# A change to a kernel

A Trainium2 kernel in Tile for eight cores. Each change is traced through the code before it is run; then its result is given, and at the end why.

## The inputs

From the reference program:

~~~python
D_MODEL = 2048
BATCH = 1
SEQ = 256
DEPTH = 1
CHUNK = 64
SB_HEADS = 16
SB_HEAD_DIM = 64
SB_WIDTH = SB_HEADS * SB_HEAD_DIM
SB_QBLOCK = 128
SW_Q_HEADS = 16
SW_KV_HEADS = 2
SW_HEAD_DIM = 64
SW_GROUP = SW_Q_HEADS // SW_KV_HEADS
SW_WIDTH = SW_Q_HEADS * SW_HEAD_DIM
SW_KV_WIDTH = SW_KV_HEADS * SW_HEAD_DIM
SW_WINDOW = 128
SW_WINDOW_CHUNKS = SW_WINDOW // CHUNK
SW_BAND = SW_WINDOW_CHUNKS * CHUNK
MIX_WIDTH = SB_WIDTH + SW_WIDTH
IN_SPLITS = (SB_WIDTH, 2 * SB_WIDTH, 3 * SB_WIDTH, 3 * SB_WIDTH + SW_WIDTH,
             3 * SB_WIDTH + SW_WIDTH + SW_KV_WIDTH)
IN_COLS = 3 * SB_WIDTH + SW_WIDTH + 2 * SW_KV_WIDTH
REL_BUCKETS = 32
REL_MAX_DIST = 128
N_GROUPS = 4
EXPERTS_PER_GROUP = 8
N_EXPERTS = N_GROUPS * EXPERTS_PER_GROUP
TOP_K_IN_GROUP = 2
D_EXPERT = 512
DEEPNORM_ALPHA = (2.0 * DEPTH) ** 0.25
DEEPNORM_BETA = (8.0 * DEPTH) ** -0.25
NORM_EPS = 1e-5
NEG_INF = -1e30
kernel_name = "hymba_stickbreak_swa_sink_hmoe_deepnorm"
def setup_float32(seed: int = 0) -> dict:
    key = jax.random.key(0)
    ks = jax.random.split(key, 20)
    f32 = jnp.float32
    nrm = lambda k, shape, s: jax.random.normal(k, shape, f32) * s
    beta = DEEPNORM_BETA
    col_scale = jnp.concatenate([
        jnp.ones((2 * SB_WIDTH,), f32), jnp.full((SB_WIDTH,), beta, f32),
        jnp.ones((SW_WIDTH + SW_KV_WIDTH,), f32), jnp.full((SW_KV_WIDTH,), beta, f32)])
    return {
        "x": nrm(ks[0], (BATCH, SEQ, D_MODEL), 1.0),
        "rel_bias": nrm(ks[1], (REL_BUCKETS, SW_Q_HEADS), 0.3),
        "w_in": nrm(ks[2], (DEPTH, D_MODEL, IN_COLS), D_MODEL ** -0.5) * col_scale,
        "sb_out_gain": 1.0 + nrm(ks[3], (DEPTH, SB_WIDTH), 0.02),
        "sw_out_gain": 1.0 + nrm(ks[4], (DEPTH, SW_WIDTH), 0.02),
        "sw_sinks": nrm(ks[5], (DEPTH, SW_Q_HEADS), 0.5),
        "w_out": nrm(ks[6], (DEPTH, MIX_WIDTH, D_MODEL), MIX_WIDTH ** -0.5 * beta),
        "ln1_g": 1.0 + nrm(ks[7], (DEPTH, D_MODEL), 0.02),
        "ln1_b": nrm(ks[8], (DEPTH, D_MODEL), 0.02),
        "w_router_group": nrm(ks[9], (DEPTH, D_MODEL, N_GROUPS), D_MODEL ** -0.5),
        "b_router_group": nrm(ks[10], (DEPTH, N_GROUPS), 0.01),
        "w_router_expert": nrm(ks[11], (DEPTH, D_MODEL, N_EXPERTS), D_MODEL ** -0.5),
        "b_router_expert": nrm(ks[12], (DEPTH, N_GROUPS, EXPERTS_PER_GROUP), 0.01),
        "w_exp_gate": nrm(ks[13], (DEPTH, N_EXPERTS, D_MODEL, D_EXPERT), D_MODEL ** -0.5),
        "w_exp_up": nrm(ks[14], (DEPTH, N_EXPERTS, D_MODEL, D_EXPERT), D_MODEL ** -0.5 * beta),
        "w_exp_down": nrm(ks[15], (DEPTH, N_EXPERTS, D_EXPERT, D_MODEL), D_EXPERT ** -0.5 * beta),
        "ln2_g": 1.0 + nrm(ks[16], (DEPTH, D_MODEL), 0.02),
        "ln2_b": nrm(ks[17], (DEPTH, D_MODEL), 0.02),
    }
def setup_float32(seed=0):
    import zlib
    import numpy as np
    out = dict(_drawn_inputs(seed))
    spreads = {}
    factors = {'sb_out_gain': 7.067,
     'sw_out_gain': 6.271,
     'sw_sinks': 8.0,
     'ln1_g': 2.679,
     'b_router_group': 8.0,
     'b_router_expert': 8.0,
     'ln2_g': 2.903,
     'ln2_b': 2.827}
    for name, (base, spread) in spreads.items():
        noise = np.random.default_rng([zlib.crc32(name.encode()), seed]).standard_normal(out[name].shape)
        drawn = base * np.exp(spread * noise) if base else spread * noise
        out[name] = __import__('jax').numpy.asarray(drawn.astype(out[name].dtype))
    for name, factor in factors.items():
        out[name] = (out[name] * factor).astype(out[name].dtype)
    return out
def setup_inputs():
    return {k: jnp.asarray(v).astype(jnp.bfloat16) for k, v in setup_float32(0).items()}
~~~

## The kernel

This version passes the check below. Lines that stand in the diff are not repeated here, as marked.

~~~python
import numpy as np
import ml_dtypes
import concourse.bass as bass
from concourse import mybir
BF = mybir.dt.bfloat16
F16 = mybir.dt.float16
F32 = mybir.dt.float32
AF = mybir.ActivationFunctionType
OP = mybir.AluOpType
AX = mybir.AxisListType
CORES = ("core_a", "core_b", "hbm")
GROUPS = [list(range(8))]
ALPHA = 2.0 ** 0.25
EPS = 1e-5
NEG = -1e30
C = 32
ET = mybir.EngineType
def input_shard_spec():
    return {
        "sb_out_gain": (None, CORES),
        "sw_out_gain": (None, CORES),
        "sw_sinks": (None, CORES),
        "rel_bias": (None, CORES),
        "w_out": (None, None, CORES),
        "w_exp_gate": (None, CORES, None, None),
        "w_exp_up": (None, CORES, None, None),
        "w_exp_down": (None, CORES, None, None),
    }
def _bucket(rel):
    half, max_exact = 16, 8
    ret = np.where(rel > 0, half, 0)
    n = np.abs(rel)
    nf = np.maximum(n, 1).astype(np.float32)
    large = max_exact + (
        np.log(nf / np.float32(max_exact)) / np.float32(np.log(128 / max_exact)) * np.float32(half - max_exact)
    ).astype(np.int32)
    large = np.minimum(large, half - 1)
    return ret + np.where(n < max_exact, n, large)
def _consts():
    k = np.arange(128)
    ident = np.eye(128)
    trip = (k[:, None] < k[None, :]).astype(np.float64)
    gsum = ((k[:, None] // 4) == (k[None, :] // 4)).astype(np.float64)
    iota1 = np.broadcast_to(np.arange(1, C + 1)[None, :], (128, C))
    oh = np.zeros((32, 192))
    r = np.arange(191) - 127
    oh[_bucket(r), np.arange(191)] = 1.0
    parts = dict(ident=ident, trip=trip, gsum=gsum, iota1=iota1)
    offs, cols, o = {}, [], 0
    for n, v in parts.items():
        offs[n] = (o, v.shape[1])
        cols.append(v)
        o += v.shape[1]
    return np.concatenate(cols, axis=1).astype(ml_dtypes.bfloat16), oh.astype(ml_dtypes.bfloat16), offs
def kernel(tc, ins, outs):
    nc = tc.nc
    out = outs[0]
    V, A, P, T, SP = nc.vector, nc.scalar, nc.gpsimd, nc.tensor, nc.sync
    arr, oh, offs = _consts()
    cdram = nc.inline_tensor(arr, name="kconsts")
    odram = nc.inline_tensor(oh, name="konehot")
    A.preload_act_table_set("natural_log_exp_and_others")
    pid = nc.partition_id()
    from contextlib import ExitStack
    with ExitStack() as st:
        cp = st.enter_context(tc.sbuf_pool(name="cp", bufs=1))
        sm = st.enter_context(tc.sbuf_pool(name="sm", bufs=1))
        wp = st.enter_context(tc.sbuf_pool(name="wp", bufs=7))
        pp = st.enter_context(tc.psum_pool(name="pp", bufs=8))
        dp = st.enter_context(tc.tile_pool(name="dp", bufs=1, space=bass.MemoryType.DRAM))
        def ps(shape, dt=F32):
            return pp.tile(shape, dt, name="ps")
        ct = cp.tile([128, arr.shape[1]], BF, name="ct")
        cv = {n: ct[:, o:o + w] for n, (o, w) in offs.items()}
        ident = cv["ident"]
        xx = wp.tile([128, 2, 4096], BF, name="w")
        x_nat = xx[:, 0, :].rearrange("p (t f) -> p t f", t=2)
        xT = xx[:, 1, :].rearrange("p (c f) -> p c f", c=16)
        w_q = wp.tile([128, 16, 512], BF, name="w")
        wk = wp.tile([128, 7168], BF, name="w")
        w_kv = wk[:, 0:4096].rearrange("p (c f) -> p c f", c=16)
        wkd = wk[:, 4096:6144].rearrange("p (c f) -> p c f", c=16)
        wvv = wk[:, 6144:7168].rearrange("p (c f) -> p c f", c=16)
        w_o = cp.tile([128, 16, 256], BF, name="w_o", tag="w_o")
        win = ins["w_in"]
        xin = ins["x"]
        stream = []
        def sdma(dst, src):
            i = SP.dma_start(out=dst, in_=src)
            if len(stream) >= 3:
                tc.add_manual_dep(
                    i.ins, stream[-3].ins.name,
                    mybir.DependencyInfo(mybir.DependencyClass.Sync, mybir.DependencyReason.DATA),
                    reason="bound the stream's depth",
                )
            stream.append(i)
            return i
        A.dma_start(out=ct[:], in_=cdram[:, :])
        for t in range(2):
            SP.dma_start(out=x_nat[:, t, :], in_=xin[0, t * 128:(t + 1) * 128, :])
        wsrc = win[0, :, bass.ds(pid * 512, 512)].rearrange("(j p) f -> p j f", p=128)
        for h in range(4):
            sdma(w_q[:, h * 4:(h + 1) * 4, :], wsrc[:, h * 4:(h + 1) * 4, :])
        ksrc = win[0, :, 4096:4352].rearrange("(j p) f -> p j f", p=128)
        for h in range(2):
            sdma(w_kv[:, h * 8:(h + 1) * 8, :], ksrc[:, h * 8:(h + 1) * 8, :])
        D = P.dma_start
        wrl = sm.tile([128, 2, 36], BF, name="wrl")
        D(out=wrl[:, :, 0:4],
          in_=ins["w_router_group"][0, bass.ds(pid * 256, 256), :].rearrange("(c p) e -> p c e", p=128))
        D(out=wrl[:, :, 4:36],
          in_=ins["w_router_expert"][0, bass.ds(pid * 256, 256), :].rearrange("(c p) e -> p c e", p=128))
        lnp = sm.tile([16, 512], BF, name="lnp")
        for k, nm in enumerate(("ln1_g", "ln1_b", "ln2_g", "ln2_b")):
            A.dma_start(out=lnp[k * 4:(k + 1) * 4, :], in_=ins[nm][0, :].rearrange("(q f) -> q f", q=4))
        ga16 = sm.tile([128, 2], BF, name="ga16")
        A.dma_start(out=ga16[:, 0:1], in_=ins["sb_out_gain"][0, :].unsqueeze(1))
        A.dma_start(out=ga16[:, 1:2], in_=ins["sw_out_gain"][0, :].unsqueeze(1))
        rb = sm.tile([32, 2], BF, name="rb")
        D(out=rb[:], in_=ins["rel_bias"][:, :])
        oh = sm.tile([32, 192], BF, name="oh")
        D(out=oh[:], in_=odram[:, :])
        sink16 = sm.tile([128, 2], BF, name="sink16")
        D(out=sink16[:], in_=ins["sw_sinks"][0, :].partition_broadcast(128))
        brc16 = sm.tile([72, 1], BF, name="brc16")
        P.memset(brc16[:], 0.0)
        D(out=brc16[36:40, :], in_=ins["b_router_group"][0, :].unsqueeze(1))
# ... lines 128 to 134 stand in the diff
                w = wp.tile([128, 16, 512], BF, name="w")
                src = ins[nm][0, e].rearrange("(j p) f -> p j f", p=128)
                for h in range(4):
                    sdma(w[:, h * 4:(h + 1) * 4, :], src[:, h * 4:(h + 1) * 4, :])
                wt[e, nm] = w
# ... lines 140 to 146 stand in the diff
                p = ps([128, 8, 128], BF)
                for c in range(8):
                    cc = h * 8 + c
                    T.transpose(p[:, c, :], x_nat[:, t, cc * 128:(cc + 1) * 128], ident)
                eng = V.tensor_copy if (t + h) % 2 == 0 else A.copy
                eng(xT[:, h * 8:(h + 1) * 8, t * 128:(t + 1) * 128], p[:])
        negones = sm.tile([128, 128], BF, name="negones")
        P.memset(negones[:], -1.0)
        onesb = sm.tile([128, 128], BF, name="onesb")
        P.memset(onesb[:], 1.0)
        trin = sm.tile([128, 128], BF, name="trin")
        P.tensor_tensor(trin[:], cv["trip"], negones[:], op=OP.add)
        addm = sm.tile([128, 3, 128], BF, name="addm")
        P.memset(addm[:, 1, :], 0.0)
        for b in (0, 2):
            P.tensor_scalar(addm[:, b, :], trin[:], -NEG, None, op0=OP.mult)
        gains = sm.tile([128, 2], F32, name="gains")
        P.tensor_copy(gains[:], ga16[:])
        sink = sm.tile([128, 2], F32, name="sink")
        P.tensor_copy(sink[:], sink16[:])
        p = ps([64, 2, 192])
        for h in range(2):
            T.matmul(p[:, h, :], rb[:, h:h + 1].to_broadcast([32, 64]), oh[:], start=True, stop=True)
        tv = sm.tile([64, 2, 192], BF, name="tv")
        V.tensor_copy(tv[:], p[:])
        tdr = dp.tile([64, 2, 192], BF, name="tdr")
        A.dma_start(out=tdr[:], in_=tv[:])
        bm = sm.tile([128, 2, 2, 128], BF, name="bm")
        tap = tdr[:].flatten()
        dsrc = bass.AP(tap.tensor, tap.offset + 63, [[383, 64], [192, 2], [1, 128]])
        A.dma_start(out=bm[64:128, :, 0, :], in_=dsrc)
        A.dma_start(out=bm[0:64, :, 1, :], in_=dsrc)
        P.tensor_copy(bm[64:128, :, 1, :], bm[64:128, :, 0, :])
        P.tensor_copy(bm[0:64, :, 0, 0:64], bm[0:64, :, 1, 64:128])
        P.memset(bm[0:64, :, 0, 64:128], NEG)
        p = ps([128, 4, 16], BF)
        for jj in range(4):
            T.transpose(p[:, jj, :], lnp[:, jj * 128:(jj + 1) * 128], ident[0:16, 0:16])
        gbT = sm.tile([128, 32], F32, name="gbT")
        V.tensor_copy(gbT[:].rearrange("p (k q j) -> p j k q", k=2, j=4), p[:, :, 0:8].rearrange("p j (k q) -> p j k q", k=2))
        g2 = sm.tile([128, 2, 512], BF, name="g2")
        sel16 = sm.tile([16, 2, 128], BF, name="sel16")
        for k in range(2):
            P.tensor_copy(sel16[:, k, :].rearrange("p (a q) -> p a q", q=4),
                          ident[0:16, (k + 2) * 4:(k + 3) * 4].unsqueeze(1).to_broadcast([16, 32, 4]))
        for k in range(2):
            p = ps([128, 512])
            T.matmul(p[:], sel16[:, k, :], lnp[:],
                     start=True, stop=True)
            A.copy(g2[:, k, :], p[:])
        gbl = sm.tile([128, 2, 2], F32, name="gbl")
        V.tensor_copy(gbl[:], gbT[:].rearrange("p (k c) -> p k c", k=2)[:, :, bass.ds(pid * 2, 2)])
        gwl = sm.tile([128, 2, 72], F32, name="gwl")
        for c in range(2):
            for k in range(2):
                P.tensor_scalar(gwl[:, c, k * 36:(k + 1) * 36], wrl[:, c, :], gbl[:, k, c:c + 1], None, op0=OP.mult)
        ones32 = sm.tile([128, 128], F32, name="ones32")
# ... lines 204 to 209 stand in the diff
        P.tensor_scalar(xa[:], xres[:], ALPHA, None, op0=OP.mult)
        kg = pid // 4
        ep = cp.tile([128, 2, 8, 256], F16, name="ep", tag="every1")
        p0, e0 = ep[:, 0], ep[:, 1]
        pg = [ps([128, 256]) for g in range(4)]
        for c in range(16):
            for g in range(4):
                T.matmul(pg[g][:], w_q[:, c, g * 128:(g + 1) * 128], xT[:, c, :], start=c == 0, stop=c == 15)
        for g in range(4):
            dst = p0[:, g:8:4, :]
            (V.tensor_copy if g % 2 == 0 else A.copy)(dst, pg[g][:].unsqueeze(1).to_broadcast([128, 2, 256]))
        with tc.collective(replica_groups=GROUPS, shared_outs=[e0], sems=1) as cc:
            (recv,) = cc.sems
            inc = cc.remote_dma_broadcast_einops(e0, p0, remote_sem=recv, rearrange="R P S F -> S P R F")
            cc.wait_inc(recv, inc, acquire=[e0])
        P.tensor_copy(wkd[:, :, 0:64], w_kv[:, :, bass.ds(kg * 64, 64)])
        P.tensor_copy(wkd[:, :, 64:128], w_kv[:, :, bass.ds(kg * 64, 64)])
        P.tensor_copy(wvv[:], w_kv[:, :, bass.ds(kg * 64 + 128, 64)])
        p = ps([128, 256])
        for c in range(16):
            T.matmul(p[:], wkd[:, c, :], xT[:, c, :], start=c == 0, stop=c == 15)
        kb = sm.tile([128, 256], F16, name="kb")
        A.copy(kb[:], p[:])
        vb = sm.tile([128, 3, 64], F16, name="vb")
        p = ps([128, 3, 64])
        for k, t0 in enumerate((0, 128, 64)):
            for c in range(16):
                T.matmul(p[:, k, :], xT[:, c, t0:t0 + 128], wvv[:, c, :], start=c == 0, stop=c == 15)
        V.tensor_copy(vb[:], p[:])
        qa = sm.tile([128, 256], F16, name="qa")
        ka = sm.tile([128, 256], F16, name="ka")
        vT = sm.tile([128, 256], F16, name="vT")
        qb = sm.tile([128, 256], F16, name="qb")
        A.mul(qa[:].unsqueeze(1), e0[:, bass.ds(kg, 1), :], 0.125)
        V.tensor_copy(ka[:].unsqueeze(1), e0[:, bass.ds(kg + 2, 1), :])
        A.mul(qb[:].unsqueeze(1), e0[:, bass.ds(kg + 6, 1), :], 0.125)
        V.tensor_copy(vT[:].unsqueeze(1), e0[:, bass.ds(kg + 4, 1), :])
        id16 = sm.tile([128, 128], F16, name="id16")
        P.tensor_copy(id16[:], ident)
        p = ps([128, 2, 128], F16)
        for t in range(2):
# ... lines 251 to 334 stand in the diff
                T.matmul(p[:, t, k:k + 1], sq[:, k, t * 128:(t + 1) * 128], onesb[:, 0:1], start=True, stop=True)
        V.tensor_copy(stv, p[:].rearrange("p t k -> p (t k)"))
        every1f = cp.tile([128, 8, 261], F32, name="every1", tag="every1")
        every1 = every1f[:].bitcast(F16)
        with tc.collective(replica_groups=GROUPS, shared_outs=[every1f[:]], sems=1) as cc:
            (recv,) = cc.sems
            inc = cc.remote_dma_broadcast_einops(every1f[:], mine1f[:], remote_sem=recv, repeat="R p f -> S p R f")
            cc.wait_inc(recv, inc, acquire=[every1f[:]])
        ss5 = sm.tile([128, 5], F32, name="ss5")
        V.tensor_reduce(ss5[:], every1f[:, :, 256:261].rearrange("p r s -> p s r"), axis=AX.X, op=OP.add)
        ss = ss5[:, 0:4].rearrange("p (t k) -> p t k", t=2)
        rs = sm.tile([128, 2, 2], F32, name="rs")
        V.tensor_scalar(ss, ss, 1.0 / 1024, EPS, op0=OP.mult, op1=OP.add)
        A.activation(rs[:], ss, AF.Ln)
        A.activation(rs[:], rs[:], AF.Exp, scale=-0.5)
        mine2f = sm.tile([128, 2, 166], F32, name="mine2")
# ... lines 351 to 377 stand in the diff
        T.matmul(p[:], cc72[:].to_broadcast([72, 128]), id32[0:72, 0:72], start=True, stop=True)
        c12 = sm.tile([128, 72], F32, name="c12")
        V.tensor_copy(c12[:], p[:])
        every2f = cp.tile([128, 8, 332], F32, name="every2")
        with tc.collective(replica_groups=GROUPS, shared_outs=[every2f[:]], sems=1) as cc:
            (recv,) = cc.sems
            inc = cc.remote_dma_broadcast_einops(every2f[:], mine2f[:].rearrange("p t f -> p (t f)"), remote_sem=recv,
                                                 repeat="R p f -> S p R f")
            cc.wait_inc(recv, inc, acquire=[every2f[:]])
        e2f = every2f[:].rearrange("p r (t f) -> p r t f", t=2)
        e2 = every2f[:].bitcast(BF).rearrange("p r (t f) -> p r t f", t=2)
        stt = sm.tile([128, 2, 38], F32, name="stt")
        for t in range(2):
            V.tensor_reduce(stt[:, t, :], e2f[:, :, t, 128:166].rearrange("p r s -> p s r"), axis=AX.X, op=OP.add)
        mu = sm.tile([128, 2], F32, name="mu")
        V.tensor_scalar(mu[:], stt[:, :, 0], 1.0 / 2048, None, op0=OP.mult)
        var = sm.tile([128, 2], F32, name="var")
        V.tensor_mul(var[:], mu[:], mu[:])
        V.scalar_tensor_tensor(var[:], stt[:, :, 1], 1.0 / 2048, var[:], op0=OP.mult, op1=OP.subtract)
        V.tensor_scalar(var[:], var[:], EPS, None, op0=OP.add)
        rstd = sm.tile([128, 2], F32, name="rstd")
        A.activation(rstd[:], var[:], AF.Ln)
        A.activation(rstd[:], rstd[:], AF.Exp, scale=-0.5)
        nmr = sm.tile([128, 2], F32, name="nmr")
        V.scalar_tensor_tensor(nmr[:], mu[:], -1.0, rstd[:], op0=OP.mult, op1=OP.mult)
        z = cp.tile([128, 2, 2048], BF, name="z")
        for t in range(2):
            zz = z[:, t, :].rearrange("p (r f) -> p r f", r=8)
            if t == 0:
                A.activation(zz, e2[:, :, t, 0:256], AF.Identity, scale=rstd[:, t:t + 1], bias=nmr[:, t:t + 1])
            else:
                P.tensor_scalar(zz, e2[:, :, t, 0:256], rstd[:, t:t + 1], nmr[:, t:t + 1], op0=OP.mult, op1=OP.add)
        lo = sm.tile([128, 2, 36], F32, name="lo")
        for t in range(2):
            V.tensor_scalar(lo[:, t, :], stt[:, t, 2:38], rstd[:, t:t + 1], None, op0=OP.mult)
            V.scalar_tensor_tensor(lo[:, t, :], c12[:, 0:36], nmr[:, t:t + 1], lo[:, t, :], op0=OP.mult, op1=OP.add)
        V.tensor_add(lo[:], lo[:], c12[:, 36:72].unsqueeze(1).to_broadcast([128, 2, 36]))
        gm = sm.tile([128, 2, 1], F32, name="gm")
        V.tensor_reduce(gm[:], lo[:, :, 0:4], axis=AX.X, op=OP.max)
        gd = sm.tile([128, 2, 4], F32, name="gd")
        V.tensor_tensor(gd[:], lo[:, :, 0:4], gm[:].to_broadcast([128, 2, 4]), op=OP.subtract)
        pen = sm.tile([128, 2, 4], F32, name="pen")
        V.tensor_scalar(pen[:], gd[:], 0.0, NEG, op0=OP.is_lt, op1=OP.mult)
        ge = sm.tile([128, 2, 4], F32, name="ge")
        A.activation(ge[:], gd[:], AF.Exp)
        gs = sm.tile([128, 2, 1], F32, name="gs")
        V.tensor_reduce(gs[:], ge[:], axis=AX.X, op=OP.add)
        el = sm.tile([128, 2, 32], F32, name="el")
        V.tensor_tensor(el[:].rearrange("p t (g e) -> p t g e", g=4), lo[:, :, 4:36].rearrange("p t (g e) -> p t g e", g=4),
                        pen[:].unsqueeze(3).to_broadcast([128, 2, 4, 8]), op=OP.add)
        m8 = sm.tile([128, 2, 8], F32, name="m8")
        for t in range(2):
            V.max(m8[:, t, :], el[:, t, :])
        sel = sm.tile([128, 2, 4], BF, name="sel")
        ex = sm.tile([128, 2, 5], F32, name="ex")
        for t in range(2):
            pass
        elo = sm.tile([128, 2, 4], F32, name="elo")
        V.tensor_copy(elo[:], el[:, :, bass.ds(pid * 4, 4)])
        V.tensor_tensor(sel[:], elo[:], m8[:, :, 1:2].to_broadcast([128, 2, 4]), op=OP.is_ge)
        V.tensor_tensor(ex[:, :, 0:4], elo[:], m8[:, :, 0:1].to_broadcast([128, 2, 4]), op=OP.subtract)
        V.tensor_tensor(ex[:, :, 4:5], m8[:, :, 1:2], m8[:, :, 0:1], op=OP.subtract)
        A.activation(ex[:], ex[:], AF.Exp)
        den = sm.tile([128, 2, 1], F32, name="den")
        V.scalar_tensor_tensor(den[:], ex[:, :, 4:5], 1.0, gs[:], op0=OP.add, op1=OP.mult)
        V.reciprocal(den[:], den[:])
        gat = sm.tile([128, 2, 4], F32, name="gat")
        V.tensor_tensor(gat[:], ex[:, :, 0:4], den[:].to_broadcast([128, 2, 4]), op=OP.mult)
        pc = ps([128, 2, 4])
        T.matmul(pc[:, 0, :], cv["trip"], sel[:, 0, :], start=True, stop=True)
        T.matmul(pc[:, 1, :], onesb[:], sel[:, 0, :], start=True, stop=False)
        T.matmul(pc[:, 1, :], cv["trip"], sel[:, 1, :], start=False, stop=True)
        pos = sm.tile([128, 2, 4], F32, name="pos")
        V.scalar_tensor_tensor(pos[:], pc[:], 1.0, sel[:], op0=OP.add, op1=OP.mult)
        S = sm.tile([128, 2, 4, C], BF, name="S", tag="qa")
        V.tensor_tensor(S[:], cv["iota1"].unsqueeze(1).unsqueeze(1).to_broadcast([128, 2, 4, C]),
                        pos[:].unsqueeze(3).to_broadcast([128, 2, 4, C]), op=OP.is_equal)
        Sg = sm.tile([128, 2, 4, C], F16, name="Sg", tag="ka")
        V.tensor_tensor(Sg[:], S[:], gat[:].unsqueeze(3).to_broadcast([128, 2, 4, C]), op=OP.mult)
        hg = cp.tile([128, 16, 4 * C], BF, name="hg")
        for cb in range(4):
            p = ps([128, 4, 128])
            for ci in range(4):
                c = cb * 4 + ci
                for t in range(2):
                    T.matmul(p[:, ci, :], z[:, t, c * 128:(c + 1) * 128], S[:, t, :, :].rearrange("p e c -> p (e c)"),
                             start=t == 0, stop=t == 1)
            for ci in range(4):
                c = cb * 4 + ci
                if c % 2 == 0:
                    V.tensor_scalar(hg[:, c, :], p[:, ci, :], gbT[:, c:c + 1], gbT[:, 16 + c:17 + c], op0=OP.mult, op1=OP.add)
                else:
                    A.activation(hg[:, c, :], p[:, ci, :], AF.Identity, scale=gbT[:, c:c + 1], bias=gbT[:, 16 + c:17 + c])
        ptr = ps([128, 2, 128], F16)
        for t in range(2):
            T.transpose(ptr[:, t, :], Sg[:, t, :, :].rearrange("p e c -> p (e c)"), id16[:])
# ... lines 474 to 480 stand in the diff
                T.matmul(pgl[:, k, c * 128:(c + 1) * 128], gbl[:, k, c:c + 1].to_broadcast([128, 128]), id32[:],
                         start=True, stop=True)
        gl = sm.tile([128, 2, 256], F32, name="gl")
        V.tensor_copy(gl[:], pgl[:])
        hl = sm.tile([128, 2, 256], F32, name="hl")
        for t in range(2):
            P.tensor_scalar(hl[:, t, :], y[:, t, :], rstd[:, t:t + 1], nmr[:, t:t + 1], op0=OP.mult, op1=OP.add)
# ... lines 488 to 501 stand in the diff
            V.tensor_scalar(sg[:], sg[:], 1.0, None, op0=OP.add)
            V.reciprocal(sg[:], sg[:])
# ... lines 504 to 563 stand in the diff
~~~

## The check

Each version is built for the chip and then run in the instruction-level simulator with its race detector on. The run must end, and the outputs must be finite and agree with the reference within bounds. A version can fail by a data race, a semaphore race, a deadlock, NaN or inf, wrong values, a read of memory that it has not written, or a refusal by the build. The simulator fills memory that was never written with NaN and refuses most reads of bytes that still belong to an earlier tile. Tile gives a tile its slot at its first write; tiles of one tag take their slots in the order in which the code first writes them, while other ready work may be reordered; a deadlock over slots is found when the kernel is built. The race detector takes semaphore waits and drains, with what follows from them, as order. Queue order serves between TensorE's matmuls and transposes, except in the row-tile case below; on another engine it does not order a compute instruction's write after an earlier compute instruction's read, whatever the distance. It also counts as data races, when nothing orders them, two engines on one PSUM bank and 32-partition quadrant, reads included; two matmuls from different row tiles of one tiling mode into one bank and quadrant; and two Pool instructions in which different Q7 cores both read or both write the same 16 partitions, the cores being counted from each operand's start partition. A wait on an engine's compute instruction covers its earlier compute instructions. Most reads of SBUF or PSUM bytes last written under another tensor's name are refused, padding included.

## Change 1, to the kernel above

~~~diff
--- before.py
+++ after.py
@@ -128,7 +128,9 @@
         D(out=brc16[40:72, :], in_=ins["b_router_expert"][0].rearrange("g e -> (g e)").unsqueeze(1))
         xres = sm.tile([128, 2, 256], BF, name="xres", tag="xres")
         D(out=xres[:], in_=xin[0, :, bass.ds(pid * 256, 256)].rearrange("(p t) f -> p t f", t=2))
-        sdma(w_o[:], ins["w_out"][0].rearrange("(j p) f -> p j f", p=128))
+        osrc = ins["w_out"][0].rearrange("(j p) f -> p j f", p=128)
+        for h in range(2):
+            sdma(w_o[:, h * 8:(h + 1) * 8, :], osrc[:, h * 8:(h + 1) * 8, :])
         wt = {}
         for e in range(4):
             for nm in ("w_exp_gate", "w_exp_up"):
@@ -140,7 +142,14 @@
             w = wp.tile([128, 4, 2048], BF, name="w")
             src = ins["w_exp_down"][0, e].rearrange("(j p) f -> p j f", p=128)
             for h in range(4):
-                sdma(w[:, :, h * 512:(h + 1) * 512], src[:, :, h * 512:(h + 1) * 512])
+                if e < 3:
+                    sdma(w[:, h, :], src[:, h, :])
+                else:
+                    for k in range(2):
+                        f = slice((h // 2) * 256, (h // 2) * 256 + 256)
+                        j = (h % 2) * 2 + k
+                        sdma(w[:, j, :].rearrange("p (q f) -> p q f", q=4)[:, :, f],
+                             src[:, j, :].rearrange("p (q f) -> p q f", q=4)[:, :, f])
             wt[e, "d"] = w
         for t in range(2):
             for h in range(2):
@@ -204,6 +213,8 @@
         P.memset(ones32[:], 1.0)
         id32 = sm.tile([128, 128], F32, name="id32")
         P.tensor_copy(id32[:], ident)
+        gs32 = sm.tile([128, 128], F32, name="gs32")
+        P.tensor_scalar(gs32[:], cv["gsum"], 1.0 / 2048, None, op0=OP.mult)
         brc = sm.tile([72, 1], F32, name="brc")
         P.tensor_copy(brc[:], brc16[:])
         xa = sm.tile([128, 2, 256], F32, name="xa")
@@ -251,84 +262,89 @@
             T.transpose(p[:, t, :], vT[:, t * 128:(t + 1) * 128], id16[:])
         va = sm.tile([128, 2, 128], F16, name="va")
         V.tensor_copy(va[:], p[:])
-        pz = [ps([128, 512]) for h in range(2)]
-        L = sm.tile([128, 2, 384], F16, name="L")
-        ab = sm.tile([128, 2, 384], F32, name="ab", tag="ab")
-        at = sm.tile([128, 2, 384], F16, name="at")
-        for h in range(2):
-            hs = slice(h * 64, (h + 1) * 64)
-            T.matmul(pz[h][:, 0:256], ka[hs, 0:128], qa[hs, :], start=True, stop=True)
-            T.matmul(pz[h][:, 256:384], ka[hs, 128:256], qa[hs, 128:256], start=False, stop=True, skip_group_check=True)
-            z = pz[h][:, 0:384]
-            A.activation(ab[:, h, :], z, AF.Abs)
-            A.activation(ab[:, h, :], ab[:, h, :], AF.Exp, scale=-1.0)
-            A.activation(ab[:, h, :], ab[:, h, :], AF.Ln, bias=1.0)
-            V.scalar_tensor_tensor(ab[:, h, :], z, 0.0, ab[:, h, :], op0=OP.max, op1=OP.add)
-            V.tensor_mul(L[:, h, :].rearrange("p (b f) -> p b f", b=3)[:, 0:3:2, :],
-                         ab[:, h, :].rearrange("p (b f) -> p b f", b=3)[:, 0:3:2, :],
-                         cv["trip"].unsqueeze(1).to_broadcast([128, 2, 128]))
-            P.tensor_copy(L[:, h, 128:256], ab[:, h, 128:256])
-        for h in range(2):
-            T.matmul(pz[h][:, 0:256], trin[:], L[:, h, 0:256], start=False, stop=True, skip_group_check=True)
-            T.matmul(pz[h][:, 256:384], trin[:], L[:, h, 256:384], start=False, stop=True, skip_group_check=True)
-        for h in range(2):
-            T.matmul(pz[h][:, 128:256], negones[:], L[:, h, 256:384], start=False, stop=True, skip_group_check=True)
-            V.scalar_tensor_tensor(ab[:, h, :], pz[h][:, 0:384], 0.0, addm[:].rearrange("p b f -> p (b f)"), op0=OP.min, op1=OP.add)
-            A.activation(at[:, h, :], ab[:, h, :], AF.Exp)
         mine1f = sm.tile([128, 261], F32, name="mine1")
         mine1 = mine1f[:].bitcast(F16)
         stv = mine1f[:, 256:260]
-        sq = sm.tile([128, 2, 256], BF, name="sq")
         p = ps([72, 1])
         for c in range(2):
             T.matmul(p[:], gwl[:, c, :], ones32[:, 0:1], start=c == 0, stop=c == 1)
         P.memset(mine1f[:, 260:261], 0.0)
         V.tensor_copy(mine1f[0:72, 260:261], p[:])
-        po = ps([128, 256])
+        sq = sm.tile([128, 2, 256], BF, name="sq")
+        pz = [ps([128, 512]) for h in range(2)]
+        L = sm.tile([128, 2, 384], F16, name="L")
+        ab = sm.tile([128, 2, 384], F32, name="ab", tag="ab")
+        at = sm.tile([128, 2, 384], F16, name="at")
         for h in range(2):
             hs = slice(h * 64, (h + 1) * 64)
-            T.matmul(po[hs, :], va[:, 0, hs], at[:, h, 0:256], start=True, stop=False)
-            T.matmul(po[hs, 128:256], va[:, 1, hs], at[:, h, 256:384], start=False, stop=True)
-        V.tensor_scalar(mine1[:, 0:256].rearrange("p (t j) -> p j t", t=2), po[:].rearrange("p (j t) -> p j t", t=2), gains[:, 0:1], None, op0=OP.mult)
-        A.activation(sq[:, 0, :].rearrange("p (t j) -> p j t", t=2), po[:].rearrange("p (j t) -> p j t", t=2), AF.Square)
-        lg = sm.tile([128, 2, 2, 128], F32, name="lg", tag="lg")
+            T.matmul(pz[h][:, 0:256], ka[hs, 0:128], qa[hs, :], start=True, stop=True)
+            T.matmul(pz[h][:, 256:384], ka[hs, 128:256], qa[hs, 128:256], start=False, stop=True, skip_group_check=True)
+            A.activation(ab[:, h, :], pz[h][:, 0:384], AF.Abs)
+        pl4 = [ps([128, 2, 128]) for h in range(2)]
         for h in range(2):
             hs = slice(h * 64, (h + 1) * 64)
-            p = ps([128, 2, 128])
             for c in range(4):
                 k0 = max(0, (c - 1) * 64)
-                T.matmul(p[(c % 2) * 64:(c % 2) * 64 + 64, c // 2, :], qb[hs, c * 64:(c + 1) * 64], kb[hs, k0:k0 + 128],
-                         start=True, stop=True)
-            V.tensor_add(lg[:, h, :, :], p[:], bm[:, h, :, :])
+                T.matmul(pl4[h][(c % 2) * 64:(c % 2) * 64 + 64, c // 2, :], qb[hs, c * 64:(c + 1) * 64],
+                         kb[hs, k0:k0 + 128], start=True, stop=False, skip_group_check=True)
+            T.matmul(pl4[h][:], ident, bm[:, h, :, :], start=False, stop=True, skip_group_check=True)
         mx = sm.tile([128, 2, 2], F32, name="mx")
-        V.tensor_reduce(mx[:], lg[:], axis=AX.X, op=OP.max)
+        for h in range(2):
+            V.tensor_reduce(mx[:, h, :], pl4[h][:], axis=AX.X, op=OP.max)
         sinkb = sink[:].unsqueeze(2).to_broadcast([128, 2, 2])
+        nmx = sm.tile([128, 2, 2], F32, name="nmx")
         V.tensor_tensor(mx[:], mx[:], sinkb, op=OP.max)
-        V.tensor_tensor(lg[:], lg[:], mx[:].unsqueeze(3).to_broadcast([128, 2, 2, 128]), op=OP.subtract)
-        A.activation(lg[:], lg[:], AF.Exp)
+        V.tensor_scalar(nmx[:], mx[:], -1.0, None, op0=OP.mult)
         se = sm.tile([128, 2, 2], F32, name="se")
         V.tensor_tensor(se[:], sinkb, mx[:], op=OP.subtract)
+        lg = sm.tile([128, 2, 2, 128], F32, name="lg", tag="lg")
+        su = sm.tile([128, 2, 2], F32, name="su")
+        for h in range(2):
+            A.activation(ab[:, h, :], ab[:, h, :], AF.Exp, scale=-1.0)
+            A.activation(ab[:, h, :], ab[:, h, :], AF.Ln, bias=1.0)
+            V.scalar_tensor_tensor(ab[:, h, :], pz[h][:, 0:384], 0.0, ab[:, h, :], op0=OP.max, op1=OP.add)
+            V.tensor_mul(L[:, h, :].rearrange("p (b f) -> p b f", b=3)[:, 0:3:2, :],
+                         ab[:, h, :].rearrange("p (b f) -> p b f", b=3)[:, 0:3:2, :],
+                         cv["trip"].unsqueeze(1).to_broadcast([128, 2, 128]))
+            P.tensor_copy(L[:, h, 128:256], ab[:, h, 128:256])
+            T.matmul(pz[h][:, 0:256], trin[:], L[:, h, 0:256], start=False, stop=True, skip_group_check=True)
+            T.matmul(pz[h][:, 256:384], trin[:], L[:, h, 256:384], start=False, stop=True, skip_group_check=True)
+            T.matmul(pz[h][:, 128:256], negones[:], L[:, h, 256:384], start=False, stop=True, skip_group_check=True)
+        for h in range(2):
+            for t in range(2):
+                A.activation(lg[:, h, t, :], pl4[h][:, t, :], AF.Exp, bias=nmx[:, h, t:t + 1],
+                             accum_out=su[:, h, t:t + 1])
         A.activation(se[:], se[:], AF.Exp)
-        su = sm.tile([128, 2, 2], F32, name="su")
-        V.tensor_reduce(su[:], lg[:], axis=AX.X, op=OP.add)
+        for h in range(2):
+            V.scalar_tensor_tensor(ab[:, h, :], pz[h][:, 0:384], 0.0, addm[:].rearrange("p b f -> p (b f)"),
+                                   op0=OP.min, op1=OP.add)
+            A.activation(at[:, h, :], ab[:, h, :], AF.Exp)
         V.tensor_add(su[:], su[:], se[:])
         V.reciprocal(su[:], su[:])
         pn = sm.tile([128, 2, 2, 128], F16, name="pn", tag="pn")
         V.tensor_tensor(pn[:], lg[:], su[:].unsqueeze(3).to_broadcast([128, 2, 2, 128]), op=OP.mult)
+        po = ps([128, 256])
+        for h in range(2):
+            hs = slice(h * 64, (h + 1) * 64)
+            T.matmul(po[hs, :], va[:, 0, hs], at[:, h, 0:256], start=True, stop=False)
+            T.matmul(po[hs, 128:256], va[:, 1, hs], at[:, h, 256:384], start=False, stop=True)
         ptr = ps([128, 2, 2, 128], F16)
         for h in range(2):
             for t in range(2):
                 T.transpose(ptr[:, h, t, :], pn[:, h, t, :], id16[:])
         pT = sm.tile([128, 2, 2, 128], F16, name="pT")
         V.tensor_copy(pT[:], ptr[:])
-        po = ps([128, 256])
+        po2 = ps([128, 256])
         for h in range(2):
             hs = slice(h * 64, (h + 1) * 64)
-            T.matmul(po[hs, 0:128], vb[:, 0, :], pT[:, h, 0, :], start=True, stop=True)
-            T.matmul(po[hs, 128:192], vb[:, 2, :], pT[:, h, 1, 0:64], start=True, stop=True)
-            T.matmul(po[hs, 192:256], vb[:, 1, :], pT[:, h, 1, 64:128], start=True, stop=True)
-        V.tensor_scalar(mine1[:, 256:512].rearrange("p (t j) -> p j t", t=2), po[:].rearrange("p (j t) -> p j t", t=2), gains[:, 1:2], None, op0=OP.mult)
-        A.activation(sq[:, 1, :].rearrange("p (t j) -> p j t", t=2), po[:].rearrange("p (j t) -> p j t", t=2), AF.Square)
+            T.matmul(po2[hs, 0:128], vb[:, 0, :], pT[:, h, 0, :], start=True, stop=True)
+            T.matmul(po2[hs, 128:192], vb[:, 2, :], pT[:, h, 1, 0:64], start=True, stop=True)
+            T.matmul(po2[hs, 192:256], vb[:, 1, :], pT[:, h, 1, 64:128], start=True, stop=True)
+        for k, pk in enumerate((po, po2)):
+            V.tensor_scalar(mine1[:, k * 256:(k + 1) * 256].rearrange("p (t j) -> p j t", t=2),
+                            pk[:].rearrange("p (j t) -> p j t", t=2), gains[:, k:k + 1], None, op0=OP.mult)
+            A.activation(sq[:, k, :].rearrange("p (t j) -> p j t", t=2), pk[:].rearrange("p (j t) -> p j t", t=2),
+                         AF.Square)
         p = ps([128, 2, 2])
         for t in range(2):
             for k in range(2):
@@ -351,27 +367,31 @@
         mine2 = mine2f[:].bitcast(BF)
         y = sm.tile([128, 2, 256], F32, name="y")
         scr = sm.tile([128, 256], F32, name="scr", tag="pn")
-        pyt = ps([128, 2, 2, 128])
-        yT = sm.tile([128, 2, 2, 128], F32, name="yT")
-        pl = ps([128, 2, 36])
-        for t in range(2):
-            m2 = mine2f[:, t, 128:166]
+        pys = []
+        for t in range(2):
             py = ps([128, 2, 256])
             for k in range(2):
                 for r in range(8):
                     T.matmul(py[:, k, :], every1[:, r, k * 256 + t * 128:k * 256 + (t + 1) * 128], w_o[:, k * 8 + r, :],
                              start=r == 0, stop=r == 7)
+            pys.append(py)
+        yT = sm.tile([128, 2, 2, 128], F32, name="yT")
+        for t in range(2):
+            m2 = mine2f[:, t, 128:166]
+            py = pys[t]
             V.scalar_tensor_tensor(y[:, t, :], py[:, 0, :], rs[:, t, 0:1], xa[:, t, :], op0=OP.mult, op1=OP.add)
             V.scalar_tensor_tensor(y[:, t, :], py[:, 1, :], rs[:, t, 1:2], y[:, t, :], op0=OP.mult, op1=OP.add,
                                    accum_out=m2[:, 0:1])
             A.activation(scr[:], y[:, t, :], AF.Square, accum_out=m2[:, 1:2])
-            P.tensor_copy(mine2[:, t, 0:256], y[:, t, :])
+            pyt = ps([128, 2, 128])
             for c in range(2):
-                T.transpose(pyt[:, t, c, :], y[:, t, c * 128:(c + 1) * 128], id32[:])
-            V.tensor_copy(yT[:, t, :, :], pyt[:, t, :, :])
+                T.transpose(pyt[:, c, :], y[:, t, c * 128:(c + 1) * 128], id32[:])
+            V.tensor_copy(yT[:, t, :, :], pyt[:])
+            A.copy(mine2[:, t, 0:256], y[:, t, :])
+            pl = ps([128, 36])
             for c in range(2):
-                T.matmul(pl[:, t, :], yT[:, t, c, :], gwl[:, c, 0:36], start=c == 0, stop=c == 1)
-            V.tensor_copy(m2[:, 2:38], pl[:, t, :])
+                T.matmul(pl[:], yT[:, t, c, :], gwl[:, c, 0:36], start=c == 0, stop=c == 1)
+            V.tensor_copy(m2[:, 2:38], pl[:])
         cc72 = sm.tile([72, 1], F32, name="cc72")
         V.tensor_add(cc72[:], ss5[0:72, 4:5], brc[:])
         p = ps([128, 72])
@@ -474,7 +494,7 @@
         Gt = sm.tile([128, 2, 128], F16, name="Gt", tag="qb")
         V.tensor_copy(Gt[:], ptr[:])
         res = cp.tile([128, 2, 2048], BF, name="res", tag="every1")
-        P.memset(res[:], 0.0)
+        V.memset(res[:], 0.0)
         pgl = ps([128, 2, 256])
         for k in range(2):
             for c in range(2):
@@ -488,14 +508,16 @@
         P.tensor_mul(hl[:], hl[:], gl[:, 0, :].unsqueeze(1).to_broadcast([128, 2, 256]))
         P.tensor_add(hl[:], hl[:], gl[:, 1, :].unsqueeze(1).to_broadcast([128, 2, 256]))
         P.tensor_scalar(res[:, :, bass.ds(pid * 256, 256)], hl[:], ALPHA, None, op0=OP.mult)
-        hids = []
+        ys = cp.tile([128, 2048], F16, name="ys")
+        yq = ys[:].rearrange("p (q f) -> p q f", q=4)
         for e in range(4):
+            es = slice(e * C, (e + 1) * C)
             p = ps([128, 2, 4, C])
             for k, nm in enumerate(("w_exp_gate", "w_exp_up")):
                 w = wt[e, nm]
                 for f in range(4):
                     for c in range(16):
-                        T.matmul(p[:, k, f, :], w[:, c, f * 128:(f + 1) * 128], hg[:, c, e * C:(e + 1) * C],
+                        T.matmul(p[:, k, f, :], w[:, c, f * 128:(f + 1) * 128], hg[:, c, es],
                                  start=c == 0, stop=c == 15)
             sg = sm.tile([128, 4, C], F32, name=f"sg{e}")
             A.activation(sg[:], p[:, 0, :, :], AF.Exp, scale=-1.0)
@@ -504,60 +526,74 @@
             V.tensor_tensor(sg[:], sg[:], p[:, 0, :, :], op=OP.mult)
             hid = sm.tile([128, 4, C], BF, name=f"hid{e}")
             V.tensor_tensor(hid[:], sg[:], p[:, 1, :, :], op=OP.mult)
-            hids.append(hid)
-        ys = cp.tile([128, 2048], F16, name="ys")
-        part = cp.tile([128, 2, 2048], BF, name="part", tag="w_o")
-        for e in range(4):
-            es = slice(e * C, (e + 1) * C)
-            for q in range(4):
-                qs = slice(q * 512, (q + 1) * 512)
-                p = ps([128, 512])
+            if e < 3:
+                pq = [ps([128, 512]) for q in range(4)]
                 for f in range(4):
-                    T.matmul(p[es, :], hids[e][:, f, :], wt[e, "d"][:, f, qs], start=f == 0, stop=f == 3)
-                (V.tensor_copy if q % 2 == 0 else A.copy)(ys[es, qs], p[es, :])
-        for q in range(4):
-            qs = slice(q * 512, (q + 1) * 512)
+                    for q in range(4):
+                        T.matmul(pq[q][es, :], hid[:, f, :], wt[e, "d"][:, f, q * 512:(q + 1) * 512],
+                                 start=f == 0, stop=f == 3)
+                for q in range(4):
+                    (V.tensor_copy if q % 2 == 0 else A.copy)(ys[es, q * 512:(q + 1) * 512], pq[q][es, :])
+        es = slice(3 * C, 4 * C)
+        wd = wt[3, "d"][:].rearrange("p j (q f) -> p j q f", q=4)
+        resq = res[:].rearrange("p t (q f) -> p t q f", q=4)
+        lt = wp.tile([128, 2, 2, 8, 256], BF, name="w")
+        part = cp.tile([128, 2, 2, 4, 256], BF, name="part", tag="w_o")
+        p2 = ps([128, 2, 256])
+        for h in range(2):
+            fs = slice(h * 256, (h + 1) * 256)
+            pc = []
             for t in range(2):
-                p = ps([128, 512])
-                T.matmul(p[:], ident, res[:, t, qs], start=True, stop=False)
-                T.matmul(p[:], Gt[:, t, :], ys[:, qs], start=False, stop=True)
-                (V.tensor_copy if t == 0 else A.copy)(part[:, t, qs], p[:])
-        lt = wp.tile([128, 2, 8, 512], BF, name="w")
-        a2a = lt[:, 0, :, :]
-        gat_all = lt[:, 1, :, :]
-        with tc.collective(replica_groups=GROUPS, shared_outs=[a2a], sems=1) as cc:
-            (recv,) = cc.sems
-            inc = cc.remote_dma_broadcast_einops(
-                a2a, part[:].rearrange("p t (q f) -> p (t q) f", q=4), remote_sem=recv,
-                rearrange="R (S p) j f -> S (p j) R f", strict_dest=True)
-            cc.wait_inc(recv, inc, acquire=[a2a])
-        p = ps([128, 512])
-        for r in range(8):
-            T.matmul(p[:], ident, a2a[:, r, :], start=r == 0, stop=r == 7)
-        y2 = sm.tile([128, 512], F32, name="y2", tag="lg")
-        st2 = sm.tile([128, 2], F32, name="st2")
-        sc2 = sm.tile([128, 512], F32, name="sc2", tag="ab")
-        A.activation(sc2[:], p[:], AF.Square, accum_out=st2[:, 1:2])
-        V.tensor_scalar(y2[:], p[:], 1.0, 0.0, op0=OP.mult, op1=OP.add, accum_out=st2[:, 0:1])
-        gs32 = sm.tile([128, 128], F32, name="gs32")
-        P.tensor_copy(gs32[:], cv["gsum"])
-        p2 = ps([128, 2])
-        T.matmul(p2[:], gs32[:], st2[:], start=True, stop=True)
-        s2 = sm.tile([128, 2], F32, name="s2")
-        V.tensor_scalar(s2[:], p2[:], 1.0 / 2048, None, op0=OP.mult)
+                for u in range(2):
+                    p = ps([128, 2, 256])
+                    T.matmul(p[:], ident, resq[:, t, u * 2:u * 2 + 2, fs], start=True, stop=False)
+                    pc.append(p)
+            for u in range(2):
+                p = ps([128, 2, 256])
+                for f in range(4):
+                    T.matmul(p[es], hid[:, f, :], wd[:, f, u * 2:u * 2 + 2, fs], start=f == 0, stop=f == 3)
+                (V.tensor_copy if u == 0 else A.copy)(yq[es, u * 2:u * 2 + 2, fs], p[es])
+            for t in range(2):
+                for u in range(2):
+                    p = pc[t * 2 + u]
+                    T.matmul(p[:], Gt[:, t, :], yq[:, u * 2:u * 2 + 2, fs], start=False, stop=True)
+                    (V.tensor_copy if u == 0 else A.copy)(part[:, h, t, u * 2:u * 2 + 2, :], p[:])
+            a2a = lt[:, 0, h]
+            with tc.collective(replica_groups=GROUPS, shared_outs=[a2a], sems=1) as cc:
+                (recv,) = cc.sems
+                inc = cc.remote_dma_broadcast_einops(
+                    a2a, part[:, h].rearrange("p t q f -> p (t q) f"), remote_sem=recv,
+                    rearrange="R (S p) j f -> S (p j) R f", strict_dest=True)
+                cc.wait_inc(recv, inc, acquire=[a2a])
+            for r in range(8):
+                T.matmul(p2[:, h, :], ident, a2a[:, r, :], start=r == 0, stop=r == 7, skip_group_check=True)
+            if h == 0:
+                y2 = sm.tile([128, 2, 256], F32, name="y2", tag="lg")
+                sc2 = sm.tile([128, 256], F32, name="sc2", tag="ab")
+                sa = [sm.tile([128, 1], F32, name=f"sa{k}") for k in range(2)]
+                sb = [sm.tile([128, 1], F32, name=f"sb{k}") for k in range(2)]
+            V.tensor_scalar(y2[:, h, :], p2[:, h, :], 1.0, 0.0, op0=OP.mult, op1=OP.add, accum_out=sa[h][:])
+            A.activation(sc2[:], p2[:, h, :], AF.Square, accum_out=sb[h][:])
+        pm = ps([128, 2])
+        for k, sx in enumerate((sa, sb)):
+            for h in range(2):
+                T.matmul(pm[:, k:k + 1], gs32[:], sx[h][:], start=h == 0, stop=h == 1, skip_group_check=True)
+        mm = sm.tile([128, 2], F32, name="mm")
+        V.tensor_copy(mm[:], pm[:])
         v2 = sm.tile([128, 2], F32, name="v2")
-        V.tensor_mul(v2[:, 0:1], s2[:, 0:1], s2[:, 0:1])
-        V.scalar_tensor_tensor(v2[:, 0:1], s2[:, 1:2], EPS, v2[:, 0:1], op0=OP.add, op1=OP.subtract)
-        A.activation(v2[:, 1:2], v2[:, 0:1], AF.Ln)
-        A.activation(v2[:, 1:2], v2[:, 1:2], AF.Exp, scale=-0.5)
-        V.tensor_scalar(y2[:], y2[:], s2[:, 0:1], v2[:, 1:2], op0=OP.subtract, op1=OP.mult)
-        V.tensor_mul(y2[:], y2[:], g2[:, 0, :])
-        fin = sm.tile([128, 512], BF, name="fin", tag="xres")
-        V.tensor_add(fin[:], y2[:], g2[:, 1, :])
-        with tc.collective(replica_groups=GROUPS, shared_outs=[gat_all], sems=1) as cc:
-            (recv,) = cc.sems
-            inc = cc.remote_dma_broadcast_einops(gat_all, fin[:], remote_sem=recv, repeat="R p f -> S p R f")
-            cc.wait_inc(recv, inc, acquire=[gat_all])
-        od = out[0].rearrange("s d -> (s d)").rearrange("(r m f) -> m r f", r=8, m=128)
-        for k in range(2):
-            SP.dma_start(out=od[:, k * 4:(k + 1) * 4, :], in_=gat_all[:, k * 4:(k + 1) * 4, :])
+        V.tensor_mul(v2[:, 0:1], mm[:, 0:1], mm[:, 0:1])
+        V.scalar_tensor_tensor(v2[:, 0:1], mm[:, 1:2], EPS, v2[:, 0:1], op0=OP.add, op1=OP.subtract)
+        P.tensor_scalar(v2[:, 1:2], v2[:, 0:1], -0.5, None, op0=OP.pow)
+        fin = sm.tile([128, 2, 256], BF, name="fin", tag="xres")
+        od = out[0].rearrange("s d -> (s d)").rearrange("(r m h f) -> m r h f", r=8, m=128, h=2)
+        g2v = g2[:].rearrange("p k (h f) -> p k h f", h=2)
+        for h in range(2):
+            E = V if h == 0 else V
+            E.scalar_tensor_tensor(y2[:, h, :], y2[:, h, :], mm[:, 0:1], g2v[:, 0, h, :], op0=OP.subtract, op1=OP.mult)
+            E.scalar_tensor_tensor(fin[:, h, :], y2[:, h, :], v2[:, 1:2], g2v[:, 1, h, :], op0=OP.mult, op1=OP.add)
+            gat = lt[:, 1, h]
+            with tc.collective(replica_groups=GROUPS, shared_outs=[gat], sems=1) as cc:
+                (recv,) = cc.sems
+                inc = cc.remote_dma_broadcast_einops(gat, fin[:, h, :], remote_sem=recv, repeat="R p f -> S p R f")
+                cc.wait_inc(recv, inc, acquire=[gat])
+            SP.dma_start(out=od[:, :, h, :], in_=gat)
~~~

### Trace

1. Hunks in order.
 - `w_o` load is split in two halves of 8.
 - Down weights: for e<3 split on dim 1. For e=3 split into 256-column pieces of each 512 block.
 - `gs32` moves up and gains the factor 1/2048.
 - Attention: the steps of the two heads are reordered, the bias add moves to TensorE in two PSUM tiles `pl4`, the exp takes `bias=nmx` and `accum_out=su`, and the second `po` is named `po2`.
 - Output projection: both `py` tiles are computed first. `pyt` and `pl` are per t, and the bf16 copy moves to ScalarE.
 - `res` memset moves to VectorE.
 - Experts: the down product is folded into the expert loop for e<3. The last expert's down product, combine, all-to-all and gather are split in halves h over `lt`, `part`, `p2`, `y2`, `sa`, `sb`, `fin`.

2. Down weights. For e<3, `w[:, h, :]` with h=0..3 covers the four rows of `[128, 4, 2048]`. For e=3:
 - h=0 gives f=0:256, j=0,1.
 - h=1 gives f=0:256, j=2,3.
 - h=2 gives f=256:512, j=0,1.
 - h=3 gives f=256:512, j=2,3.
 Each call covers all four q, so 4 × 2 × 4 × 256 = 8192 elements are written once each. `w_o` halves are 0:8 and 8:16. Complete.

3. `pz` group. `T.matmul(pz[h][:, 0:256], ..., start=True)` clears the bank's bits on all four quadrants and sets columns 0..255. The next matmul at 256:384 has `start=False`, finds clear bits and overwrites. The later `trin` and `negones` matmuls, all `start=False`, then add on set bits everywhere in 0:384. ScalarE's Abs and VectorE's max read in between, which the Trainium skill's PSUM page allows for a synchronised read. Correct.

4. `pl4` group. Shape `[128, 2, 128]` F32 is 1024 bytes per partition, so both halves (columns 0..127 and 128..255) lie in one 2 KiB bank. Is the flag pattern sound when `ident` × `bm` is to be added afterwards with `start=False`? By hand for h=0:
 - c=0: partitions 0:64, columns 0:128, `start=True`. Bits of quadrants 0,1 are cleared, and columns 0..127 are set.
 - c=1: partitions 64:128, columns 0:128, `start=True`. The same on quadrants 2,3.
 - c=2: partitions 0:64, columns 128:256, `start=True`. The whole bank on quadrants 0,1 is cleared again, columns 0..127 included; only columns 128..255 are set.
 - c=3: partitions 64:128, columns 128:256, `start=True`. The same on quadrants 2,3.
 After c=3, the data of columns 0..127 is still there, but its bits are clear on every quadrant.

5. Next comes `T.matmul(pl4[h][:], ident, bm[:, h, :, :], start=False, stop=True, skip_group_check=True)` over columns 0..255. The Trainium skill's PSUM page states that a matmul without `first_mm` adds where the bit is set and overwrites where it is clear, and that `first_mm` clears the whole bank on the quadrants touched. So columns 128..255 get q·k + bias, and columns 0..127 get the bias alone. The q·k logits of tile t=0, queries 0 to 127, are lost for both heads on every core. `skip_group_check=True` silences a group check and does not alter the bits.

6. Does anything restore them? `V.tensor_reduce(mx[:, h, :], pl4[h][:], ...)` and `A.activation(lg[:, h, t, :], pl4[h][:, t, :], AF.Exp, ...)` read `pl4` directly; nothing adds q·k again. In the old code each product was only overwritten and then added to `bm` on VectorE, so cleared bits did not matter. The result stays finite: `bm` holds bias values or -1e30, the row maximum is at least the sink, and the denominator is positive.

7. Is the error large enough? The lost logits are products of 64-wide heads with scale 0.125, so of order one. The softmax of half the tokens is replaced by a bias-only softmax on all 16 heads. A large sink shrinks a head's output, but `rs` normalises over all 1024 columns, so the error is not scaled away. It goes through `w_out`, the norm and the expert selection. The bounds are not printed, yet an error across 128 of 256 tokens is far above rounding.

8. Would a race come first? The row-tile products with `hs` start at rows 0 for h=0 and 64 for h=1, and go to different tiles `pl4[0]` and `pl4[1]`. Two live tiles have separate banks. The following K=128 matmul is the full-array mode, not another row tile of one mode. No conflict.

9. Other PSUM groups.
 - `py`: the k=0 group ends before k=1 starts.
 - `p2[:, h, :]`: the h=0 group ends before the h=1 clear, which leaves data intact.
 - `pm`: column 0 is complete before column 1 starts.
 - `pq[q]`: four interleaved groups, but in four tiles, hence four banks.
 - `pc`: each tile opens with `ident` and closes with `Gt` in its own bank.
 - `po`: h=0 and h=1 lie in different quadrants, and the second matmul adds on set bits 128:256.
 All sound.

10. Slots. PSUM in one half h has four `pc`, two `p` and `p2`: seven of eight. `p2` is first written after the h=0 combine, and h=1's `pc` tiles come after that in code, reusing evacuated slots. `lt` is `2*2*8*256*2` = 16384 bytes, the size of `w_q`, and it follows the expert tiles, whose early ones are finished. No cycle shows.

11. Tail. `gs32` already carries 1/2048, so `mm` is mean and mean square, and `v2` is E[y²] + EPS − mean². `pow` −0.5 on Pool gets a positive input in SBUF. `fin` becomes (y2−mean)·g·rstd + b, the old formula. `od` with `(r m h f)` matches 512 = 2·256. `part[:, h]` is (t q) f with 8 rows j, as before. `ys` partitions 0..95 are written by e<3 and 96..127 by e=3 before `Gt` reads them. Nothing wrong found.

12. Ranking. The lost q·k logits in step 5 are certain on every schedule, since the clears and the `ident` matmul run in TensorE order. They are finite and raise no error, so the forecast is a run that ends with outputs differing from the reference. The remaining doubt is a builder rule on one of the new operands, for which no printed line gives a cause.

Verdict before the run: it gives wrong values (chance of passing: 4 in 100).

### Result

The version was refused by the build.

~~~text
AssertionError: tensor_scalar on nc.gpsimd: op0=pow and op1=bypass must each be one of bypass, add, subtract, mult, max, min, is_equal, is_gt, is_ge, is_le, is_lt, the Pool engine's TENSOR_SCALAR op set (neuron-cc: NCC_IXCG966 "Instruction engine check failed (Pool)"; a bit-vector op pair is a Vector-engine-only form there, NCC_IBIR766). not_equal and the bit-vector ops run on nc.vector.tensor_scalar; divide, pow, mod and abs_max on neither engine's tensor_scalar
~~~

## Trying a fix

The message refuses a `tensor_scalar` on `nc.gpsimd` with `op0=pow`, `op1=bypass`; it lists `pow` among the ops that neither engine's `tensor_scalar` takes. The change's only such line is `P.tensor_scalar(v2[:, 1:2], v2[:, 0:1], -0.5, None, op0=OP.pow)`, where Ln and Exp with `scale=-0.5` stood before. Trace step 11 passed it. Moving it to `V` would be refused too, so this repair forms the inverse root on ScalarE, as `rs` and `rstd` do. The refusal also hides the wrong values of step 5: in `pl4`, the `start=True` of c=2 and c=3 clears the bits of columns 0 to 127, so the `ident` product overwrites them. The clear must come only from c=0 and c=1, which open the two quadrant pairs, keeping the bias on TensorE.

~~~diff
--- before.py
+++ after.py
@@ -287,5 +287,5 @@
                 k0 = max(0, (c - 1) * 64)
                 T.matmul(pl4[h][(c % 2) * 64:(c % 2) * 64 + 64, c // 2, :], qb[hs, c * 64:(c + 1) * 64],
-                         kb[hs, k0:k0 + 128], start=True, stop=False, skip_group_check=True)
+                         kb[hs, k0:k0 + 128], start=c < 2, stop=False, skip_group_check=True)
             T.matmul(pl4[h][:], ident, bm[:, h, :, :], start=False, stop=True, skip_group_check=True)
         mx = sm.tile([128, 2, 2], F32, name="mx")
@@ -584,5 +584,6 @@
         V.tensor_mul(v2[:, 0:1], mm[:, 0:1], mm[:, 0:1])
         V.scalar_tensor_tensor(v2[:, 0:1], mm[:, 1:2], EPS, v2[:, 0:1], op0=OP.add, op1=OP.subtract)
-        P.tensor_scalar(v2[:, 1:2], v2[:, 0:1], -0.5, None, op0=OP.pow)
+        A.activation(v2[:, 1:2], v2[:, 0:1], AF.Ln)
+        A.activation(v2[:, 1:2], v2[:, 1:2], AF.Exp, scale=-0.5)
         fin = sm.tile([128, 2, 256], BF, name="fin", tag="xres")
         od = out[0].rearrange("s d -> (s d)").rearrange("(r m h f) -> m r h f", r=8, m=128, h=2)
~~~

Ln and Exp with scale -0.5 give the same inverse root, in a form the kernel already builds. With `start=c < 2`, c=2 and c=3 find clear bits in columns 128 to 255 and overwrite, and `ident` then adds the bias on all 256 columns. No tile or slot is added. What remains is a fault the early refusal hid, perhaps in the split collectives, the order over slots, or another operand rule; none shows in the printed lines, so a pass is likelier. Chance of passing: 77 in 100.

The patched version passed the check.

The run confirms that the patched version builds and agrees with the reference; it was not run on a chip. The patch cures both faults and gives up only the move of the inverse root to Pool, while the bias add stays on TensorE. One run tested both hunks together, so that `start=True` in all four products would have failed the check is not proven by itself. The printed code shows no other place to mend.

## Why change 1 failed

The deciding rule comes from the message: which operations an engine's `tensor_scalar` may hold is settled while the kernel is built, whatever the operand's sign or memory. Before the change `A.activation` with `AF.Ln` and then `AF.Exp` took the root, which needs no such operation. For `pl4`, the removed code added `bm` on VectorE, so no product relied on the written-bits.

On a chip. The build refuses this version, so no program exists and nothing reaches a chip.

The trace in hindsight. Step 11 went wrong. It wrote "`pow` −0.5 on Pool gets a positive input in SBUF", testing the operand's sign and memory and assuming that Pool's tensor_scalar has the operation. Step 12 then said that no printed line gave cause for a builder rule, although this line was the cause. Its forecast of a run that ends, and the verdict of wrong values, were therefore false as well: the version never ran.

The printed code gave a hint, not a proof: the removed tail and both other inverse square roots, `rs` and `rstd`, use `AF.Ln` then `AF.Exp` with `scale=-0.5`. The other Pool `tensor_scalar` calls printed use only `OP.mult` and `OP.add`. A new op on an engine needed its own check.

Steps 4 and 5 hold by the PSUM rule that they cite, but their effect was not run by itself: the build stopped first, and the patched version mends `pl4` along with the root.

To carry over. When a change introduces an ALU op on an engine's `tensor_scalar` that no printed line uses there, check that the engine's instruction accepts that op, apart from whether its operands and arithmetic are right.
